# A change to a kernel

A Trainium2 kernel in Tile. Each change is traced through the code before it is run; then its result is given, and at the end why.

## The inputs

From the reference program:

~~~python
D_MODEL = 1024
BATCH = 1
SEQ = 2048
DEPTH = 2
GRID_W = 64
CTX_LEN = 256
D_MIX = D_MODEL
W_F = D_MIX // 4
W_ATT = D_MIX // 4
W_CONV = D_MIX // 4
W_POOL = D_MIX // 4
HEAD_DIM = 64
N_HEADS = W_ATT // HEAD_DIM
N_KV_HEADS = N_HEADS // 2
GQA = N_HEADS // N_KV_HEADS
KV_DIM = N_KV_HEADS * HEAD_DIM
ATT_SCALE = HEAD_DIM ** -0.5
ROPE_FREQS = HEAD_DIM // 4
ROPE_THETA = 10000.0
Q_BLOCK = 128
F_HEADS = 4
F_DIM = W_F // F_HEADS
CONV_W = 3
POOL_WINDOWS = (2, 4, 8, 16)
POOL_DIM = W_POOL // len(POOL_WINDOWS)
EPS = 1e-6
SPLIT_WIDTHS = (W_ATT, KV_DIM, KV_DIM, W_ATT, W_F, W_F, W_CONV, W_CONV, W_CONV, W_CONV, W_POOL, W_POOL)
D_IN = sum(SPLIT_WIDTHS)
kernel_name = "hymba_style_parallel_hybrid_dit"
_drawn_inputs = setup_inputs
def setup_inputs(seed: int = 0) -> dict:
    key = jax.random.key(seed)
    ks = jax.random.split(key, 20)
    f32 = jnp.float32
    nrm = lambda k, shape: jax.random.normal(k, shape, f32)
    return {
        "x": nrm(ks[0], (BATCH, SEQ, D_MODEL)),
        "c": nrm(ks[1], (BATCH, D_MODEL)),
        "ctx": nrm(ks[2], (BATCH, CTX_LEN, D_MODEL)),
        "c_ctx": nrm(ks[3], (D_MODEL,)),
        "w_mod": nrm(ks[4], (DEPTH, D_MODEL, 3 * D_MODEL)) * (0.5 * D_MODEL ** -0.5),
        "b_mod": nrm(ks[5], (DEPTH, 3 * D_MODEL)) * 0.02,
        "norm_g": 1.0 + 0.05 * nrm(ks[6], (DEPTH, D_MODEL)),
        "w_in": nrm(ks[7], (DEPTH, D_MODEL, D_IN)) * D_MODEL ** -0.5,
        "q_gain": 1.0 + 0.05 * nrm(ks[8], (DEPTH, HEAD_DIM)),
        "k_gain": 1.0 + 0.05 * nrm(ks[9], (DEPTH, HEAD_DIM)),
        "w_fourier": nrm(ks[10], (DEPTH, W_F, W_F)) * W_F ** -0.5,
        "conv_w": nrm(ks[11], (DEPTH, CONV_W, W_CONV)) * CONV_W ** -0.5,
        "conv_b": nrm(ks[12], (DEPTH, W_CONV)) * 0.02,
        "pool_w": nrm(ks[13], (DEPTH, len(POOL_WINDOWS), POOL_DIM, POOL_DIM)) * POOL_DIM ** -0.5,
        "pool_scale": 1.0 + 0.1 * nrm(ks[14], (DEPTH, W_POOL)),
        "w_out": nrm(ks[15], (DEPTH, D_MIX, D_MODEL)) * D_MIX ** -0.5,
    }
def setup_inputs(seed=0):
    import zlib
    import numpy as np
    out = dict(_drawn_inputs(seed))
    spreads = {}
    factors = {'ctx': 8.0,
     'c_ctx': 8.0,
     'b_mod': 2.788,
     'q_gain': 8.0,
     'k_gain': 8.0,
     'conv_b': 8.0,
     'pool_scale': 4.677}
    for name, (base, spread) in spreads.items():
        noise = np.random.default_rng([zlib.crc32(name.encode()), seed]).standard_normal(out[name].shape)
        drawn = base * np.exp(spread * noise) if base else spread * noise
        out[name] = __import__('jax').numpy.asarray(drawn.astype(out[name].dtype))
    for name, factor in factors.items():
        out[name] = (out[name] * factor).astype(out[name].dtype)
    return out
~~~

## The kernel

This version passes the check below. Parts that the changes do not touch are left out, as marked.

~~~python
import math
from contextlib import ExitStack
import numpy as np
import concourse.bass as bass
import concourse.tile as tile
from concourse import bass_isa, mybir
from concourse._compat import with_exitstack
F32 = mybir.dt.float32
F32R = mybir.dt.float32r
F16 = mybir.dt.float16
BF16 = mybir.dt.bfloat16
ACTF = mybir.ActivationFunctionType
# ... lines 13 to 17 left out
D = 1024
KC = 8
NCTX = 256
SEQ = 2048
G = NCTX + SEQ
EPS = 1e-6
BLK = [(0, 256)] + [(256 + 512 * i, 512) for i in range(4)]
Q0, K0, V0, ZA, UF, ZF, BC, CC, HC, ZC, UP, ZP = 0, 2, 3, 4, 6, 8, 10, 12, 14, 16, 18, 20
MO_F, MO_C, MO_P, MO_A = 0, 2, 4, 6
Z_F, Z_A, Z_C, Z_P = 0, 2, 4, 6
MIX_ROWS = [0, 1, 4, 5, 6, 7, 2, 3]
R_C, R_L, L_ROWS = 0, 16, 42
R_G, R_BM, R_CW, R_CB, R_PS = 0, 8, 32, 38, 40
# ... lines 31 to 34 left out
TINY = 1e-30
SMALL = 1e-17
@with_exitstack
def hybrid_kernel(ctx: ExitStack, tc: tile.TileContext, T, out):
    nc = tc.nc
    PE, ACT, DVE, POOL, SP = nc.tensor, nc.scalar, nc.vector, nc.gpsimd, nc.sync
# ... lines 41 to 45 left out
    wsp_p = pool("wsp", 6)
    mod_p = pool("mod", 2)
    sm = pool("sm", 3)
# ... lines 49 to 56 left out
    st_bank, mx_bank, pv_bank, fl_bank = (ring(t) for t in ("st", "mx", "pv", "fl"))
    tok_bank, aux_bank, gate_bank = ring("st", "pv"), ring("mx", "fl"), ring("st", "fl")
    def big(shape, dt, name):
        return slot.tile(shape, dt, tag="s", name=name)
    def wst(shape, dt, name):
        return wst_p.tile(shape, dt, tag="wst", name=name)
    mixd = tc.dram_tile([8, 128, G], F32, name="mixd")
    zd = tc.dram_tile([8, 128, G], F32, name="zd")
    qd = tc.dram_tile([18, 128, 4, 192], F16, name="qd")
    kd = tc.dram_tile([18, 128, 256], F16, name="kd")
    vd = tc.dram_tile([18, 128, 128], F32, name="vd")
    ud = tc.dram_tile([2, 18, 128, 128], F32, name="ud")
    xd = tc.dram_tile([G, D], F32, name="xd")
    id32 = const.tile([128, 128], F32, name="id32")
    SP.dma_start(out=id32, in_=T["k_id"])
    nvec = R_L + DEPTH * L_ROWS
    vrow = big([nvec, 128], F32, "vrow")
    SP.dma_start(out=vrow, in_=T["vecs"])
    id16 = const.tile([128, 128], F16, name="id16")
    DVE.tensor_copy(out=id16, in_=id32)
# ... lines 77 to 84 left out
    PE.transpose(out=pst[:, 0:nvec], in_=vrow, identity=id32[0:nvec, 0:nvec])
    DVE.tensor_copy(out=vec, in_=pst[:, 0:nvec])
# ... lines 87 to 89 left out
    ACT.copy(out=sc[:, :, 0:2], in_=sc32)
    DVE.tensor_tensor(out=sc[:, :, 2:4], in0=sc32, in1=sc[:, :, 0:2].bitcast(F32), op=ALU.subtract)
    gain = const.tile([128, DEPTH, 4, 64], F32, name="gain")
    edge = const.tile([128, 2, 16], F32, name="edge")
    invw = const.tile([128, 2], F32, name="invw")
    cd = const.tile([128, 2, 128], F32, name="cd")
    def col(L, r, n=1):
        o = R_L + L * L_ROWS + r
        return vec[:, o:o + n]
    def absmax(src, name="am"):
        mx = sm.tile([128, 1], F32, tag="mx", name="mx")
        DVE.tensor_reduce(out=mx, in_=src, axis=AX.X, op=ALU.max, apply_absolute_value=True)
        am = sm.tile([128, 1], F32, tag="am", name=name)
        POOL.partition_all_reduce(am, mx, 128, RED.absmax)
        return am
    def root(sumsq):
        q = sm.tile([128, 1], F32, tag="am", name="q")
        POOL.partition_all_reduce(q, sumsq, 128, RED.max)
# ... lines 108 to 115 stand in the diff
        return s, inv
    def split_scaled(src, s, hi, lo):
        ACT.activation(out=hi, in_=src, func=ACTF.Copy, scale=s)
        DVE.scalar_tensor_tensor(out=lo, in0=src, scalar=s, in1=hi, op0=ALU.mult, op1=ALU.subtract)
    modT = {}
    def modulate(L, c, bank, tp, wide=256):
        if L not in modT:
            modT[L] = mod_p.tile([128, 24, 2], F32, tag="modT", name="modT")
        o = bank()
        late = []
        def product(k, f, hi, lo):
            a = slice(f, f + wide)
            PE.matmul(out=o[0:4, a], lhsT=sc[:, k, :], rhs=hi, start=(k == 0 and f == 0), stop=False, skip_group_check=True)
            PE.matmul(out=o[0:2, a], lhsT=sc[:, k, 0:2], rhs=lo, start=False, stop=(k == KC - 1), skip_group_check=True)
        for i in range(KC // 2):
            w = (big if wide == 512 else wst)([128, 2, 512], F32, "wm")
            SP.dma_start(out=w, in_=T["w_mod"][L, c, i].rearrange("p (k f) -> p k f", k=2))
            for j in range(2):
                k = 2 * i + j
                for f in range(0, 512, wide):
                    a = slice(f, f + wide)
                    hi = tp.tile([128, wide], F32R, tag="hi", name="wmh")
                    ACT.copy(out=hi, in_=w[:, j, a])
                    lo = tp.tile([128, wide], F32R, tag="lo", name="wml")
                    DVE.tensor_tensor(out=lo, in0=w[:, j, a], in1=hi.bitcast(F32), op=ALU.subtract)
                    if late:
                        product(*late.pop())
# ... lines 143 to 149 stand in the diff
            PE.transpose(out=pt[:, j, :], in_=row[:, j * 128:(j + 1) * 128], identity=id32[0:4, 0:4])
        m = modT[L][:, 4 * c:4 * c + 4, :]
        DVE.tensor_tensor(out=m, in0=pt[:, :, 0:2], in1=col(L, R_BM + 4 * c, 4).unsqueeze(2).to_broadcast([128, 4, 2]), op=ALU.add)
        DVE.tensor_tensor(out=m, in0=pt[:, :, 2:4], in1=m, op=ALU.add)
    aff = {}
    def affine(L):
        m = modT[L]
        ab = mod_p.tile([128, 2, KC, 2], F32, tag="ab", name="ab")
        t = sm.tile([128, KC, 2], F32, tag="abt", name="abt")
        DVE.scalar_tensor_tensor(out=ab[:, 0], in0=m[:, 8:16, :], scalar=1.0,
                                 in1=col(L, R_G, 8).unsqueeze(2).to_broadcast([128, KC, 2]), op0=ALU.add, op1=ALU.mult)
        u = sm.tile([128, KC, 2], F32, tag="abu", name="abu")
        DVE.scalar_tensor_tensor(out=t, in0=ab[:, 0], scalar=-1.0, in1=ab[:, 0], op0=ALU.mult, op1=ALU.max)
        DVE.scalar_tensor_tensor(out=u, in0=m[:, 0:8, :], scalar=-1.0, in1=m[:, 0:8, :], op0=ALU.mult, op1=ALU.max)
        DVE.scalar_tensor_tensor(out=t, in0=t, scalar=32.0, in1=u, op0=ALU.mult, op1=ALU.add)
        am = absmax(t.rearrange("p k s -> p (k s)"))
        inv = mod_p.tile([128, 1], F32, tag="invh", name="invh")
        DVE.tensor_scalar(out=inv, in0=am, scalar1=TINY, scalar2=2.0 ** -14, op0=ALU.max, op1=ALU.mult)
        s = sm.tile([128, 1], F32, tag="sh", name="sh")
        DVE.reciprocal(s, inv)
        DVE.tensor_scalar(out=ab[:, 0], in0=ab[:, 0], scalar1=s, scalar2=None, op0=ALU.mult)
        DVE.tensor_scalar(out=ab[:, 1], in0=m[:, 0:8, :], scalar1=s, scalar2=None, op0=ALU.mult)
        aff[L] = (ab, inv)
    hT = {}
    def alloc_h(b):
        n = BLK[b][1]
        per = 2048 // n
        hT[b] = [[big([128, per, n], F16, f"h{b}{part}{i}") for i in range(KC // per)] for part in range(2)]
    def h_ap(b, part, k, t0, n, nk=1):
        per = 2048 // BLK[b][1]
        t = hT[b][part][k // per]
        return t[:, k % per, t0:t0 + n] if nk == 1 else t[:, k % per:k % per + nk, t0:t0 + n]
    def rms_scale(ss, n, count, tag):
        ms = sm.tile([128, 8], F32, tag=tag, name=tag)[:, 0:n]
# ... lines 184 to 221 stand in the diff
        ps = bank()[:, 0:n]
        for k in range(KC):
            for i, (wp, hp) in enumerate(PASSES):
                PE.matmul(out=ps, lhsT=w[:, wp, k, :], rhs=h_ap(b, hp, k, 0, n),
                          start=(k == 0 and i == 0), stop=(k == KC - 1 and i == 2))
            if k % 2:
                yield n
        return ps
    def tok_major(w, b):
        nt = BLK[b][1] // 128
        ps = tok_bank()[:, 0:nt * 128].rearrange("p (t f) -> p t f", f=128)
        for t in range(nt):
            for k in range(KC):
                for i, (wp, hp) in enumerate(PASSES):
                    PE.matmul(out=ps[:, t, :], lhsT=h_ap(b, hp, k, t * 128, 128), rhs=w[:, wp, k, :],
                              start=(k == 0 and i == 0), stop=(k == KC - 1 and i == 2))
        return ps
    stat = {}
    def track(L, o, spare):
        c = stat[L][1]
        ACT.activation(out=spare, in_=o, func=ACTF.Square, accum_out=stat[L][0][:, c:c + 1])
# ... lines 243 to 249 stand in the diff
        POOL.memset(zms, 0.0)
        vms = mod_p.tile([128, 8], F32, tag="vms", name="vms")
        POOL.memset(vms, 0.0)
        stat[L] = [mxs, 0, zms, 0, vms]
        def buf(name):
            return tp.tile([128, 512], F32, tag="s", name=name)
        def fourier_in(j, w, b):
            g0, n = BLK[b]
            ps = tok_major(w[0], b)
            u = buf("u")[:, 0:n].rearrange("p (t f) -> p t f", f=128)
            ACT.activation(out=u, in_=ps, func=ACTF.Copy, scale=w[1])
            SP.dma_start(out=ud[j, g0 // 128:(g0 + n) // 128].rearrange("t p f -> p t f"), in_=u)
        def values(w, b):
            g0, n = BLK[b]
            ps = tok_major(w[0], b)
# ... lines 265 to 271 stand in the diff
        DVE.tensor_scalar(out=gi, in0=gm, scalar1=TINY, scalar2=8.0 / 2.0 ** 14, op0=ALU.max, op1=ALU.mult)
        gs = sm.tile([128, 1], F32, tag="gs", name="gs")
        DVE.reciprocal(gs, gi)
        gk = sm.tile([128, 1], F32, tag="gk", name="gk")
        DVE.tensor_scalar(out=gk, in0=gm, scalar1=TINY, scalar2=LOGIT / 2.0 ** 14, op0=ALU.max, op1=ALU.mult)
        gq = tp.tile([128, 4, 64], F32, tag="gq", name="gq")
        DVE.tensor_scalar(out=gq[:, 0:2], in0=gain[:, L, 0:2], scalar1=gs, scalar2=None, op0=ALU.mult)
        DVE.tensor_scalar(out=gq[:, 2:4], in0=gain[:, L, 2:4], scalar1=gk, scalar2=None, op0=ALU.mult)
        def rope_table(b, key):
            i = 2 if key else 0
            if b == 0:
                return gq[:, i].unsqueeze(1).to_broadcast([128, 2, 64]), None
            tb = tp.tile([128, 2, 4, 64], F32, tag="rope", name="rope")
            t0 = (BLK[b][0] - NCTX) // 128
            SP.dma_start(out=tb, in_=T["k_rope"][:, :, t0:t0 + 4, :])
            for a in range(2):
                POOL.tensor_tensor(out=tb[:, a], in0=tb[:, a], in1=gq[:, i + a].unsqueeze(1).to_broadcast([128, 4, 64]), op=ALU.mult)
            return tb[:, 0], tb[:, 1]
        def heads(g, w, b, table):
            g0, n = BLK[b]
            nt = n // 128
            ps = tok_major(w[0], b)
            p4 = ps.rearrange("p t (h f) -> p t h f", h=2)
            sq = buf("sq")[:, 0:n]
            ACT.activation(out=sq.rearrange("p (t f) -> p t f", f=128), in_=ps, func=ACTF.Square, scale=w[1])
            ss = sm.tile([128, 8], F32, tag="ssq", name="ssq")[:, 0:2 * nt]
            DVE.tensor_reduce(out=ss, in_=sq.rearrange("p (a f) -> p a f", f=64), axis=AX.X, op=ALU.add)
            rs = rms_scale(ss, 2 * nt, 64, "rq")
            POOL.tensor_scalar(out=rs, in0=rs, scalar1=w[1], scalar2=1.0, op0=ALU.mult, op1=ALU.mult)
            q = buf("q")[:, 0:n]
            q4 = q.rearrange("p (t h f) -> p t h f", h=2, f=64)
            c, s = table
            DVE.tensor_tensor(out=q4, in0=p4, in1=c.unsqueeze(2).to_broadcast([128, nt, 2, 64]), op=ALU.mult)
            if s is not None:
                r = buf("r")[:, 0:n]
                r4 = r.rearrange("p (t h f) -> p t h f", h=2, f=64)
                for a in range(2):
                    DVE.tensor_tensor(out=r4[:, :, :, 32 * a:32 * a + 32], in0=p4[:, :, :, 32 - 32 * a:64 - 32 * a],
                                      in1=s[:, :, 32 * a:32 * a + 32].unsqueeze(2).to_broadcast([128, nt, 2, 32]), op=ALU.mult)
                POOL.tensor_tensor(out=q, in0=q, in1=r, op=ALU.add)
            q3 = q.rearrange("p (a f) -> p a f", f=64)
            DVE.tensor_tensor(out=q3, in0=q3, in1=rs.unsqueeze(2).to_broadcast([128, 2 * nt, 64]), op=ALU.mult)
            if g == K0:
                o = tp.tile([128, 4, 2, 2, 64], F16, tag="ko", name="ko")[:, 0:nt]
                oh = o[:, :, :, 0, :].rearrange("p t h f -> p (t h) f")
                ol = o[:, :, :, 1, :].rearrange("p t h f -> p (t h) f")
                ACT.copy(out=oh, in_=q3)
                POOL.tensor_tensor(out=ol, in0=q3, in1=oh, op=ALU.subtract)
                SP.dma_start(out=kd[g0 // 128:(g0 + n) // 128].rearrange("t p c -> p t c"),
                             in_=o.rearrange("p t h s f -> p t (h s f)"))
            else:
                o = tp.tile([128, 4, 2, 3, 64], F16, tag="qo", name="qo")[:, 0:nt]
                o3 = o.rearrange("p t h s f -> p (t h) s f")
                ACT.copy(out=o3[:, :, 0:2, :], in_=q3.unsqueeze(2).to_broadcast([128, 2 * nt, 2, 64]))
                POOL.tensor_tensor(out=o3[:, :, 2, :], in0=q3, in1=o3[:, :, 0, :], op=ALU.subtract)
# ... lines 327 to 350 stand in the diff
                z = tp.tile([128, 512], F32, tag="z", name="z")[:, 0:n]
                ACT.activation(out=z, in_=ps, func=ACTF.Silu, scale=iz)
                if row in (Z_A, Z_A + 1):
                    c = stat[L][3]
                    DVE.tensor_reduce(out=stat[L][2][:, c:c + 1], in_=z, axis=AX.X, op=ALU.max, apply_absolute_value=True)
                    stat[L][3] += 1
                SP.dma_start(out=zd[row, :, g0:g0 + n], in_=z)
    def local_groups(L, tp):
        blocks = layer_blocks(L)
        def ebuf(name):
            return tp.tile([128, 536], F32, tag="e", name=name)
# ... lines 362 to 373 left out
        for j in range(2):
# ... lines 375 to 377 left out
            tb = bb = None
            for b in blocks:
                g0, n = BLK[b]
                first, last = ends(b)
                pt, pb = tb, bb
                lo = 0 if first else -8
                hi = n if last else n - 8
# ... lines 385 to 387 left out
                ps = yield from feat_major(wc, b, fl_bank)
                c_sb = ebuf("c_sb")
                ACT.activation(out=c_sb[:, 0:n], in_=ps, func=ACTF.Copy, scale=ic)
                ps = yield from feat_major(wh, b, fl_bank)
                tb = ebuf("tb")
                DVE.scalar_tensor_tensor(out=tb[:, 16:16 + n], in0=ps, scalar=ih, in1=c_sb[:, 0:n], op0=ALU.mult, op1=ALU.mult)
                halo(tb, pt, b, 16)
                ps = yield from feat_major(wb, b, fl_bank)
                bb = ebuf("bb")
                ACT.activation(out=bb[:, 8:8 + n], in_=ps, func=ACTF.Copy, scale=ib)
# ... lines 398 to 411 stand in the diff
            POOL.memset(pw32, 0.0)
            for i in range(2):
                SP.dma_start(out=pw32[64 * i:64 * i + 64, 64 * i:64 * i + 64], in_=T["pool_w"][L, 2 * j + i])
            pw = tp.tile([128, 2, 128], F32R, tag="pw", name="pw")
            ACT.copy(out=pw[:, 0], in_=pw32)
            DVE.tensor_tensor(out=pw[:, 1], in0=pw32, in1=pw[:, 0].bitcast(F32), op=ALU.subtract)
            ub = None
            for b in blocks:
                g0, n = BLK[b]
                first, last = ends(b)
# ... lines 422 to 431 stand in the diff
                c0, c1 = 16 + lo, 16 + hi
                W = ebuf("W")
                def add(o, src, d, a, e, p0=0, p1=128):
                    POOL.tensor_tensor(out=o[p0:p1, a:e], in0=src[p0:p1, a - d[0]:e - d[0]], in1=src[p0:p1, a + d[1]:e + d[1]], op=ALU.add)
                A = ebuf("A")
                if j == 0:
                    add(W, ub, (1, 0), c0, c1, 0, 64)
                    add(A, ub, (1, 0), c0 - 1, c1 + 1, 64, 128)
                    add(W, A, (1, 1), c0, c1, 64, 128)
                else:
                    add(A, ub, (1, 0), c0 - 7, c1 + 7)
                    B = ebuf("B")
                    add(B, A, (1, 1), c0 - 6, c1 + 6)
                    add(W, B, (2, 2), c0, c1, 0, 64)
                    add(A, B, (2, 2), c0 - 4, c1 + 4, 64, 128)
                    add(W, A, (4, 4), c0, c1, 64, 128)
                if first:
# ... lines 449 to 470 stand in the diff
    def fourier(L, tp):
        def ub(shape, dt, name):
            return tp.tile(shape, dt, tag="u", name=name)
        wf = ub([128, 2, 256], F32, "wf")
        SP.dma_start(out=wf, in_=T["w_fourier"][L].rearrange("(j p) f -> p j f", p=128))
        wms = [tp.tile([128, 2, 2, 256], F32R, tag="wm", name=f"wm{i}") for i in range(2)]
        wm = lambda hl, cs, j, f: wms[hl][:, cs, j, 128 * f:128 * f + 128]
        for cs in range(2):
            for j in range(2):
                ps = mx_bank()[:, 0:256]
                PE.matmul(out=ps, lhsT=cd[:, cs, :], rhs=wf[:, j, :], start=True, stop=True)
                split_r((wms[0][:, cs, j, :], wms[1][:, cs, j, :]), ps)
        def dft(dst, terms, n):
            ps = mx_bank()[:, 0:256]
            k = 0
            for data, table in terms:
                for dp, tp_ in ((0, 0), (0, 1), (1, 0)):
                    PE.matmul(out=ps, lhsT=data[:, dp, :], rhs=table[:, tp_, :], start=(k == 0), stop=(k == 3 * len(terms) - 1))
                    k += 1
            split_r(dst, ps)
        c = math.cos(math.pi / 4)
        c1, c3 = math.cos(math.pi / 8), math.cos(3 * math.pi / 8)
        pq = {}
# ... lines 494 to 500 stand in the diff
            ee, ab_ = us
            def tt(o, a, b_, op, eng=DVE):
                eng.tensor_tensor(out=o, in0=a, in1=b_, op=op)
            def stt(o, a, s, b_, op1):
                DVE.scalar_tensor_tensor(out=o, in0=a, scalar=s, in1=b_, op0=ALU.mult, op1=op1)
            AD, SU = ALU.add, ALU.subtract
            tt(oo[:, 1:8], us[0][:, 1:8], us[1][:, 7:0:-1], SU)
            tt(ee[:, 1:8], us[0][:, 1:8], us[1][:, 7:0:-1], AD, POOL)
            tt(oo[:, 0], us[0][:, 0], us[1][:, 0], SU)
# ... lines 510 to 517 left out
            Dp = lambda i: cd_[:, 3 + i]
            b0, b1, e4, o4 = ee[:, 0], oo[:, 0], ee[:, 4], oo[:, 4]
            X = lambda i: tmp[:, i]
            tr, ti = {}, {}
            def piece(name):
# ... lines 523 to 529 stand in the diff
                split_r((trd[:, 0], trd[:, 1]), tr[k])
                terms = [(trd, tab[:, :, 128:384])]
                if k in ti:
                    tid = tp.tile([128, 2, 128], F32R, tag="td", name="tid")
                    split_r((tid[:, 0], tid[:, 1]), ti[k])
                    terms.append((tid, tab[:, :, 0:256]))
                if k % 4 == 0:
                    for hl in range(2):
                        pq[j, k // 4, hl] = big([128, 4, 256], F32R, "pq") if k < 8 else tp.tile([128, 1, 256], F32R, tag=f"pq8{j}{hl}", name="pq8")
# ... lines 539 to 592 left out
        if L == 0:
# ... lines 594 to 598 left out
            tab = ub([128, 2, 2, 256], F32R, "tabc")
            split_r((tab[:, 0], tab[:, 1]), tab32)
            pqs = [ub([128, 2, 2, 256], F32R, f"pqc{i}") for i in range(2)]
            for j in range(2):
                for k in range(2):
                    t32 = tp.tile([128, 128], F32, tag="t32", name="t32")
                    DVE.tensor_tensor(out=t32, in0=uc[:, j, 0, :], in1=uc[:, j, 1, :], op=ALU.subtract if k else ALU.add)
                    td = tp.tile([128, 2, 128], F32R, tag="td", name="td")
                    split_r((td[:, 0], td[:, 1]), t32)
                    dft((pqs[0][:, j, k, :], pqs[1][:, j, k, :]), [(td, tab[:, :, k, :])], 256)
            for f in range(2):
                e, osb = mix_channels(wm, f, lambda hl, j, s: pqs[hl][:, j, :, 128 * s:128 * s + 128], 2, tp)
# ... lines 611 to 648 left out
        osb = tp.tile([128, 4, 128], F32, tag="osb", name="osb")[:, 0:nk]
        ACT.copy(out=osb, in_=part(1))
# ... lines 651 to 656 left out
        DVE.tensor_copy(out=vinv, in_=vi)
        vmk = mod_p.tile([128, 1], F32, tag="vmk", name="vmk")
        DVE.tensor_copy(out=vmk, in_=vm)
# ... lines 660 to 692 left out
    class Head:
        def __init__(self, L, kvs, b, h, tp):
            self.L, self.kvs, self.b, self.h, self.tp = L, kvs, b, h, tp
        def front(self):
            b, h, tp, kvs = self.b, self.h, self.tp, self.kvs
            g0, n = BLK[b]
            nt = n // 128
# ... lines 700 to 702 left out
            pt = mx_bank(F16)
# ... lines 704 to 719 left out
            pt = mx_bank(F16)
# ... lines 721 to 730 left out
        def main(self):
            b, h, tp, V = self.b, self.h, self.tp, self.kvs["V"]
            n = BLK[b][1]
            nt = n // 128
# ... lines 735 to 768 left out
        def back(self, o32):
            L, b, h, tp, acc = self.L, self.b, self.h, self.tp, self.acc
            g0, n = BLK[b]
            nt = n // 128
            if h % 2 == 0:
                o32[0] = tp.tile([128, 4, 128], F32, tag="o32", name="o32")[:, 0:nt]
            o = o32[0]
            rc = sm.tile([128, 4], F32, tag="rc", name="rc")[:, 0:nt]
            DVE.reciprocal(rc, acc[:, :, 64])
# ... lines 778 to 783 stand in the diff
                SP.dma_start(out=zt, in_=zd[Z_A + j, :, g0:g0 + n])
                pt = mx_bank()
                for t in range(nt):
                    PE.transpose(out=pt[:, t * 128:(t + 1) * 128], in_=o[:, t, :], identity=id32)
                DVE.tensor_tensor(out=zt, in0=pt[:, 0:n], in1=zt, op=ALU.mult)
                SP.dma_start(out=mixd[MO_A + j, :, g0:g0 + n], in_=zt)
    def attention(heads):
        o32 = [None]
        for _ in heads[0].front():
            pass
        for i, hd in enumerate(heads):
            ahead = heads[i + 1].front() if i + 1 < len(heads) else iter(())
# ... lines 796 to 807 stand in the diff
        zm = absmax(zms)
        q = sm.tile([128, 1], F32, tag="mx", name="q")
        DVE.tensor_reduce(out=q, in_=mxs, axis=AX.X, op=ALU.max)
        mm = root(q)
        m = sm.tile([128, 1], F32, tag="mm", name="mm")
        DVE.tensor_tensor(out=m, in0=zm, in1=kvs["vm"], op=ALU.mult)
        DVE.tensor_tensor(out=m, in0=m, in1=mm, op=ALU.max)
        fs, fi = scales(m, 2.0 ** 14, "f", SMALL)
        f = mod_p.tile([128, 1], F32, tag="f", name="f")
        DVE.tensor_copy(out=f, in_=fs)
        fm["f"] = f
        s, wi = fm["wo"]
        for k in MIX_ROWS:
            st = wst([128, 1024], F32, "wst")
# ... lines 822 to 825 left out
        fm["inv"] = mod_p.tile([128, 1], F32, tag="oinvk", name="oinvk")
        DVE.tensor_tensor(out=fm["inv"], in0=fi, in1=wi, op=ALU.mult)
    def out_scale(L):
        del wo[:]
        wmx = sm.tile([128, 8], F32, tag="wmx", name="wmx")
        for k in range(KC):
            st = wst([128, 1024], F32, "wst")
# ... lines 833 to 835 left out
        DVE.tensor_reduce(out=q, in_=wmx, axis=AX.X, op=ALU.max)
        m = root(q)
        wi = mod_p.tile([128, 1], F32, tag="woi", name="woi")
        DVE.tensor_scalar(out=wi, in0=m, scalar1=SMALL, scalar2=2.0 ** -14, op0=ALU.max, op1=ALU.mult)
# ... lines 840 to 844 left out
        DVE.tensor_tensor(out=dg, in0=id32.unsqueeze(1).to_broadcast([128, 8, 128]),
                          in1=modT[L][:, 16:24, s_].unsqueeze(2).to_broadcast([128, 8, 128]), op=ALU.mult)
        g = tp.tile([128, 1024], F32, tag="gate", name="gate")
        for half in range(2):
# ... lines 849 to 852 left out
    def source(L, tok):
        if L > 0:
            return xd[tok:tok + 128]
        return T["ctx"][tok:tok + 128] if tok < NCTX else T["x"][tok - NCTX:tok - NCTX + 128]
    def project(L, blocks, tp):
        f = fm["f"]
        toks = [BLK[b][0] + t * 128 for b in blocks for t in range(BLK[b][1] // 128)]
        def load(tok):
            mx = tp.tile([128, 8, 128], F32, tag="mix", name="mix")
            SP.dma_start(out=mx, in_=mixd[:, :, tok:tok + 128].rearrange("c p t -> p c t"))
            xt = tp.tile([128, D], F32, tag="x", name="xt")
            SP.dma_start(out=xt, in_=source(L, tok))
            ml = tp.tile([128, 2, 8, 128], F16, tag="ml", name="ml")
            split_scaled(mx, f, ml[:, 0], ml[:, 1])
            return xt, ml
        for i, tok in enumerate(toks):
# ... lines 869 to 872 left out
            if i == 0:
                ahead = load(tok)
            xt, ml = ahead
            if i + 1 < len(toks):
                ahead = load(toks[i + 1])
# ... lines 878 to 890 left out
    def steps(gen, n):
        for _ in range(n):
            if next(gen, 0) == 0:
                return
    def chain(*gens):
        for g in gens:
            yield from g
    SP.dma_start(out=gain, in_=T["gains"].partition_broadcast(128))
    SP.dma_start(out=edge, in_=T["k_edge"])
# ... lines 900 to 923 stand in the diff
            steps(gen, 1)
            for j, (g, n) in enumerate(others):
                k = n * (i + 1) // total
                steps(g, k - done[j])
                done[j] = k
        for g, _ in others:
            steps(g, 1 << 30)
    for L in range(DEPTH):
# ... lines 932 to 948 stand in the diff
            out_scale(L)
            att = attention([Head(L, kvs, b, h, ap) for b in blocks for h in range(4)])
            early = blocks[:-2]
            n = sum(4 * (2 if b == 0 else 18) for b in early)
            spread(att, [(fill, 8 * 4 * nb - 8)], n)
        with ExitStack() as st:
            tp = TagPool(st, tc, f"p{L}", {"mix": 1, "ml": 2, "ot": 1, "gate": 1, "x": 2})
            project_setup(L, kvs)
            steps(att, 12)
            spread(att, [(project(L, early, tp), sum(BLK[b][1] // 16 for b in early))], 2 * 72 - 12)
            steps(att, 1)
            right.close()
# ... lines 961 to 976 stand in the diff
        self.p = {k: st.enter_context(tc.tile_pool(name=f"{name}_{k}", bufs=n, side=side, reuse_waits="tile")) for k, n in bufs.items()}
    def tile(self, shape, dt, tag, name):
        return self.p[tag].tile(shape, dt, tag=tag, name=name)
def _constants():
# ... lines 981 to 983 left out
    inv = (f4(10000.0) ** (-np.arange(16, dtype=f4) / f4(16))).astype(f4)
    pos = np.arange(SEQ)
    row = ((pos // 64).astype(f4)[:, None] * inv).astype(f8)
# ... lines 987 to 1012 left out
    invw = np.zeros((128, 2))
    for i, w in enumerate((2, 4, 8, 16)):
        j, r = i // 2, slice(64 * (i % 2), 64 * (i % 2) + 64)
        left, right = w // 2, w - 1 - w // 2
        invw[r, j] = 1.0 / w
# ... lines 1018 to 1023 left out
def kernel(**inputs):
# ... lines 1025 to 1035 left out
    for L in range(DEPTH):
# ... lines 1037 to 1051 left out
    arrays, T = {}, {}
    for name, v in ins.items():
        v = np.ascontiguousarray(v)
        arrays[f"in_{name}_dram"] = v
        T[name] = nc.dram_tensor(f"in_{name}_dram", v.shape, mybir.dt.from_np(v.dtype), kind="ExternalInput").ap()
# ... lines 1057 to 1061 left out
~~~

## The check

Each version is built for the chip and then run in the instruction-level simulator with its race detector on. The run must end, and the outputs must be finite and agree with the reference within bounds. A version can fail by a data race, a semaphore race, a deadlock, NaN or inf, wrong values, a read of memory that it has not written, or a refusal by the build. The simulator fills memory that was never written with NaN and refuses most reads of bytes that still belong to an earlier tile. Tile gives a tile its slot at its first write; tiles of one tag take their slots in the order in which the code first writes them, while other ready work may be reordered; a deadlock over slots is found when the kernel is built.

## Change 1, to the kernel above

~~~diff
--- before.py
+++ after.py
@@ -108,8 +108,9 @@
         r = sm.tile([128, 1], F32, tag="root", name="root")
         POOL.tensor_tensor(out=r, in0=q, in1=ph_, op=ALU.pow)
         return r
-    def scales(am, top, tag, floor=TINY):
-        inv = sm.tile([128, 1], F32, tag=tag + "i", name=tag + "i")
+    def scales(am, top, tag, floor=TINY, inv=None):
+        if inv is None:
+            inv = sm.tile([128, 1], F32, tag=tag + "i", name=tag + "i")
         DVE.tensor_scalar(out=inv, in0=am, scalar1=floor, scalar2=1.0 / top, op0=ALU.max, op1=ALU.mult)
         s = sm.tile([128, 1], F32, tag=tag + "s", name=tag + "s")
         DVE.reciprocal(s, inv)
@@ -143,7 +144,7 @@
                     late.append((k, f, hi, lo))
             yield
         product(*late.pop())
-        row = big([4, 512], F32, "row") if wide == 512 else tp.tile([4, 512], F32, tag="row", name="row")
+        row = tp.tile([4, 512], F32, tag="row", name="row")
         DVE.tensor_copy(out=row, in_=o[0:4])
         pt = bank()[:, 0:16].rearrange("p (g r) -> p g r", r=4)
         for j in range(4):
@@ -184,38 +185,54 @@
         POOL.tensor_scalar(out=ms, in0=ss, scalar1=1.0 / count, scalar2=EPS, op0=ALU.mult, op1=ALU.add)
         POOL.tensor_tensor(out=ms, in0=ms, in1=nh[:, 0:n], op=ALU.pow)
         return ms
-    def prep_tile(L, b, t, xt, tmp, psum):
-        ab, _ = aff[L]
+    def prep(L, b, tp, psum):
         s = 1 if b == 0 else 0
-        xn = tmp.tile([128, D], F32, tag="xn", name="xn")
-        ss = sm.tile([128, 1], F32, tag="ss", name="ss")
-        ACT.activation(out=xn, in_=xt, func=ACTF.Square, accum_out=ss)
-        rstd = rms_scale(ss, 1, D, "rx")
-        ACT.activation(out=xn, in_=xt, func=ACTF.Copy, scale=rstd)
-        for half in range(2):
-            pt = psum()
-            for j in range(4):
-                k = 4 * half + j
-                PE.transpose(out=pt[:, j * 128:(j + 1) * 128], in_=xn[:, k * 128:(k + 1) * 128], identity=id32)
-            h32 = tmp.tile([128, 4, 128], F32, tag="h32", name="h32")
-            for j in range(4):
-                k = 4 * half + j
-                DVE.tensor_scalar(out=h32[:, j, :], in0=pt[:, j * 128:(j + 1) * 128], scalar1=ab[:, 0, k, s:s + 1],
-                                  scalar2=ab[:, 1, k, s:s + 1], op0=ALU.mult, op1=ALU.add)
-            hi = h_ap(b, 0, 4 * half, t * 128, 128, 4)
-            ACT.copy(out=hi, in_=h32)
-            POOL.tensor_tensor(out=h_ap(b, 1, 4 * half, t * 128, 128, 4), in0=h32, in1=hi, op=ALU.subtract)
-    def load_w(L, g):
+        g0, n = BLK[b]
+        def load(t):
+            xt = tp.tile([128, D], F32, tag="x", name="xt")
+            ACT.dma_start(out=xt, in_=source(L, g0 + t * 128))
+            return xt
+        ahead = load(0)
+        for t in range(n // 128):
+            xt = ahead
+            if (t + 1) * 128 < n:
+                ahead = load(t + 1)
+            xn = tp.tile([128, D], F32, tag="xn", name="xn")
+            ss = sm.tile([128, 1], F32, tag="ss", name="ss")
+            ACT.activation(out=xn, in_=xt, func=ACTF.Square, accum_out=ss)
+            rstd = rms_scale(ss, 1, D, "rx")
+            ACT.activation(out=xn, in_=xt, func=ACTF.Copy, scale=rstd)
+            yield
+            if t == 0:
+                alloc_h(b)
+            for half in range(2):
+                pt = psum()
+                for j in range(4):
+                    k = 4 * half + j
+                    PE.transpose(out=pt[:, j * 128:(j + 1) * 128], in_=xn[:, k * 128:(k + 1) * 128], identity=id32)
+                h32 = tp.tile([128, 4, 128], F32, tag="h32", name="h32")
+                for j in range(4):
+                    k = 4 * half + j
+                    DVE.tensor_scalar(out=h32[:, j, :], in0=pt[:, j * 128:(j + 1) * 128], scalar1=aff[L][0][:, 0, k, s:s + 1],
+                                      scalar2=aff[L][0][:, 1, k, s:s + 1], op0=ALU.mult, op1=ALU.add)
+                hi = h_ap(b, 0, 4 * half, t * 128, 128, 4)
+                ACT.copy(out=hi, in_=h32)
+                POOL.tensor_tensor(out=h_ap(b, 1, 4 * half, t * 128, 128, 4), in0=h32, in1=hi, op=ALU.subtract)
+    def load_w(L, g, spare=False):
         st = wst([128, 1024], F32, "wst")
         SP.dma_start(out=st, in_=T["w_in"][L, g])
-        w = wsp_p.tile([128, 2, KC, 128], F16, tag="w", name="w")
+        w = big([128, 2, KC, 128], F16, "w") if spare else wsp_p.tile([128, 2, KC, 128], F16, tag="w", name="w")
         sq = sm.tile([128, 1], F32, tag="mx", name="sq")
         ACT.activation(out=w[:, 0].rearrange("p k f -> p (k f)").bitcast(BF16), in_=st, func=ACTF.Square, accum_out=sq)
-        s, m = scales(root(sq), 2.0 ** 14, "w", SMALL)
+        inv = (mod_p if spare else wsp_p).tile([128, 1], F32, tag="winv", name="winv")
+        s, _ = scales(root(sq), 2.0 ** 14, "w", SMALL, inv)
         split_scaled(st, s, w[:, 0].rearrange("p k f -> p (k f)"), w[:, 1].rearrange("p k f -> p (k f)"))
-        inv = wsp_p.tile([128, 1], F32, tag="winv", name="winv")
-        DVE.tensor_tensor(out=inv, in0=m, in1=aff[L][1], op=ALU.mult)
+        if L in aff:
+            unscale(L, inv)
         return w, inv
+    def unscale(L, inv):
+        DVE.tensor_tensor(out=inv, in0=inv, in1=aff[L][1], op=ALU.mult)
+    TOKEN_W = (UF, UF + 1, K0, V0, Q0, Q0 + 1)
     PASSES = ((0, 0), (1, 0), (0, 1))
     def feat_major(w, b, bank):
         n = BLK[b][1]
@@ -243,7 +260,7 @@
         stat[L][1] += 1
     def layer_blocks(L):
         return list(range(5)) if L == 0 else list(range(1, 5))
-    def token_groups(L, tp):
+    def token_groups(L, tp, ws):
         mxs = mod_p.tile([128, 80], F32, tag="mxs", name="mxs")
         POOL.memset(mxs, 0.0)
         zms = mod_p.tile([128, 16], F32, tag="zms", name="zms")
@@ -265,7 +282,7 @@
             v = buf("vr")[:, 0:n]
             ACT.activation(out=v.rearrange("p (t f) -> p t f", f=128), in_=ps, func=ACTF.Copy, scale=w[1])
             DVE.tensor_reduce(out=vms[:, b:b + 1], in_=v, axis=AX.X, op=ALU.max, apply_absolute_value=True)
-            SP.dma_start(out=vd[g0 // 128:(g0 + n) // 128].rearrange("t p f -> p t f"), in_=v.rearrange("p (t f) -> p t f", f=128))
+            ACT.dma_start(out=vd[g0 // 128:(g0 + n) // 128].rearrange("t p f -> p t f"), in_=v.rearrange("p (t f) -> p t f", f=128))
         gm = sm.tile([128, 1], F32, tag="gm", name="gm")
         DVE.tensor_reduce(out=gm, in_=gain[:, L, 0, :], axis=AX.X, op=ALU.max, apply_absolute_value=True)
         gi = sm.tile([128, 1], F32, tag="gi", name="gi")
@@ -327,24 +344,31 @@
                 h0 = 2 * (g - Q0)
                 SP.dma_start(out=qd[g0 // 128:(g0 + n) // 128, :, h0:h0 + 2, :].rearrange("t p h c -> p t (h c)"),
                              in_=o.rearrange("p t h s f -> p t (h s f)"))
-        wu = [load_w(L, UF), load_w(L, UF + 1)]
-        wv, wk = load_w(L, V0), load_w(L, K0)
-        wq = [load_w(L, Q0), load_w(L, Q0 + 1)]
+        ws = ws + [load_w(L, g) for g in TOKEN_W[len(ws):]]
+        wu, (wk, wv), wq = ws[0:2], ws[2:4], ws[4:6]
         def block(b):
             on = b in layer_blocks(L)
             if on:
                 for j in range(2):
+                    yield
                     fourier_in(j, wu[j], b)
-            heads(K0, wk, b, rope_table(b, True))
+            table = rope_table(b, True)
+            yield
+            heads(K0, wk, b, table)
+            yield
             values(wv, b)
             if on:
                 table = rope_table(b, False)
                 for j in range(2):
+                    yield
                     heads(Q0 + j, wq[j], b, table)
         return block
     def gate_groups(L, tp):
-        for row, g in enumerate((ZF, ZF + 1, ZA, ZA + 1, ZC, ZC + 1, ZP, ZP + 1)):
-            wz, iz = load_w(L, g)
+        groups = (ZF, ZF + 1, ZA, ZA + 1, ZC, ZC + 1, ZP, ZP + 1)
+        ws = [load_w(L, g, i < 2) for i, g in enumerate(groups[0:2])]
+        for row, g in enumerate(groups):
+            ws += [load_w(L, g) for g in groups[row + 2:row + 3]]
+            wz, iz = ws[row]
             for b in layer_blocks(L):
                 g0, n = BLK[b]
                 ps = yield from feat_major(wz, b, gate_bank)
@@ -398,14 +422,48 @@
                 halo(bb, pb, b, 8)
                 y = ebuf("y")[:, 0:w]
                 c0 = 16 + lo
-                POOL.tensor_scalar(out=y, in0=tb[:, c0:c0 + w], scalar1=col(L, R_CW + 2 + j), scalar2=col(L, R_CB + j),
-                                   op0=ALU.mult, op1=ALU.add)
+                ACT.activation(out=y, in_=tb[:, c0:c0 + w], func=ACTF.Identity, scale=col(L, R_CW + 2 + j), bias=col(L, R_CB + j))
                 DVE.scalar_tensor_tensor(out=y, in0=tb[:, c0 - 1:c0 - 1 + w], scalar=col(L, R_CW + j), in1=y, op0=ALU.mult, op1=ALU.add)
                 DVE.scalar_tensor_tensor(out=y, in0=tb[:, c0 + 1:c0 + 1 + w], scalar=col(L, R_CW + 4 + j), in1=y, op0=ALU.mult, op1=ALU.add)
                 POOL.tensor_tensor(out=y, in0=y, in1=bb[:, 8 + lo:8 + hi], op=ALU.mult)
                 POOL.tensor_tensor(out=y, in0=y, in1=z, op=ALU.mult)
                 track(L, y, z)
                 SP.dma_start(out=mixd[MO_C + j, :, g0 + lo:g0 + hi], in_=y)
+        late = []
+        def differences(j, W, ub, z, w, c0):
+            DVE.scalar_tensor_tensor(out=W[:, c0:c0 + w], in0=W[:, c0:c0 + w], scalar=invw[:, j:j + 1], in1=ub[:, c0:c0 + w],
+                                     op0=ALU.mult, op1=ALU.subtract)
+            dh = tp.tile([128, 520], F32R, tag="dh", name="dh")
+            dl = tp.tile([128, 520], F32R, tag="dl", name="dl")
+            ACT.copy(out=dh[:, 0:w], in_=W[:, c0:c0 + w])
+            DVE.tensor_tensor(out=dl[:, 0:w], in0=W[:, c0:c0 + w], in1=dh[:, 0:w].bitcast(F32), op=ALU.subtract)
+            return dh, dl
+        def mixed(j, pw, d, z, w, g):
+            dh, dl = d
+            o = ebuf("o")[:, 0:w]
+            for a, e in ((0, min(w, 512)), (512, w)):
+                if e <= a:
+                    continue
+                ps = fl_bank()[:, 0:e - a]
+                PE.matmul(out=ps, lhsT=pw[:, 0], rhs=dh[:, a:e], start=True, stop=False)
+                PE.matmul(out=ps, lhsT=pw[:, 1], rhs=dh[:, a:e], start=False, stop=False)
+                PE.matmul(out=ps, lhsT=pw[:, 0], rhs=dl[:, a:e], start=False, stop=True)
+                DVE.scalar_tensor_tensor(out=o[:, a:e], in0=ps, scalar=col(L, R_PS + j), in1=z[:, a:e], op0=ALU.mult, op1=ALU.mult)
+            track(L, o, z)
+            SP.dma_start(out=mixd[MO_P + j, :, g:g + w], in_=o)
+        def finish(p, stage):
+            if stage == 0:
+                z = ebuf("zp")[:, 0:p["w"]]
+                SP.dma_start(out=z, in_=zd[Z_P + p["j"], :, p["g"]:p["g"] + p["w"]])
+                p["z"] = z
+                p["d"] = differences(p["j"], p["W"], p["ub"], z, p["w"], p["c0"])
+            else:
+                mixed(p["j"], p["pw"], p["d"], p["z"], p["w"], p["g"])
+        def due(step):
+            while late and late[0][0] <= step:
+                _, p, stage = late.pop(0)
+                finish(p, stage)
+        step = 0
         for j in range(2):
             wu, iu = load_w(L, UP + j)
             pw32 = tp.tile([128, 128], F32, tag="pw32", name="pw32")
@@ -422,10 +480,15 @@
                 pu = ub
                 lo = 0 if first else -8
                 hi = n if last else n - 8
-                w = hi - lo
-                z = ebuf("zp")[:, 0:w]
-                SP.dma_start(out=z, in_=zd[Z_P + j, :, g0 + lo:g0 + hi])
-                ps = yield from feat_major(wu, b, fl_bank)
+                gen = feat_major(wu, b, fl_bank)
+                for _ in range(KC // 2):
+                    yield next(gen)
+                    step += 1
+                    due(step)
+                try:
+                    next(gen)
+                except StopIteration as e:
+                    ps = e.value
                 ub = ebuf("ub")
                 ACT.activation(out=ub[:, 16:16 + n], in_=ps, func=ACTF.Copy, scale=iu)
                 halo(ub, pu, b, 16)
@@ -449,22 +512,14 @@
                     POOL.tensor_tensor(out=W[:, c0:c0 + 8], in0=W[:, c0:c0 + 8], in1=edge[:, j, 0:8], op=ALU.mult)
                 if last:
                     POOL.tensor_tensor(out=W[:, c1 - 8:c1], in0=W[:, c1 - 8:c1], in1=edge[:, j, 8:16], op=ALU.mult)
-                DVE.scalar_tensor_tensor(out=W[:, c0:c1], in0=W[:, c0:c1], scalar=invw[:, j:j + 1], in1=ub[:, c0:c1], op0=ALU.mult, op1=ALU.subtract)
-                dh = tp.tile([128, 520], F32R, tag="dh", name="dh")
-                dl = tp.tile([128, 520], F32R, tag="dl", name="dl")
-                ACT.copy(out=dh[:, 0:w], in_=W[:, c0:c1])
-                DVE.tensor_tensor(out=dl[:, 0:w], in0=W[:, c0:c1], in1=dh[:, 0:w].bitcast(F32), op=ALU.subtract)
-                o = ebuf("o")[:, 0:w]
-                for a, e in ((0, min(w, 512)), (512, w)):
-                    if e <= a:
-                        continue
-                    ps = fl_bank()[:, 0:e - a]
-                    PE.matmul(out=ps, lhsT=pw[:, 0], rhs=dh[:, a:e], start=True, stop=False)
-                    PE.matmul(out=ps, lhsT=pw[:, 1], rhs=dh[:, a:e], start=False, stop=False)
-                    PE.matmul(out=ps, lhsT=pw[:, 0], rhs=dl[:, a:e], start=False, stop=True)
-                    DVE.scalar_tensor_tensor(out=o[:, a:e], in0=ps, scalar=col(L, R_PS + j), in1=z[:, a:e], op0=ALU.mult, op1=ALU.mult)
-                track(L, o, z)
-                SP.dma_start(out=mixd[MO_P + j, :, g0 + lo:g0 + hi], in_=o)
+                p = {"j": j, "pw": pw, "W": W, "ub": ub, "g": g0 + lo, "w": hi - lo, "c0": c0}
+                late.append((step + 5, p, 0))
+                late.append((step + 7, p, 1))
+                late.sort(key=lambda e: e[0])
+        while late:
+            yield 1
+            step += 1
+            due(step)
     def split_r(dst, src, act_in=None):
         ACT.copy(out=dst[0], in_=src)
         DVE.tensor_tensor(out=dst[1], in0=src, in1=dst[0].bitcast(F32), op=ALU.subtract)
@@ -494,7 +549,7 @@
         for j in range(2):
             us = [ub([128, 8, 128], F32, f"u{j}{i}") for i in range(2)]
             for i in range(2):
-                SP.dma_start(out=us[i], in_=ud[j, 2 + 8 * i:10 + 8 * i].rearrange("t p f -> p t f"))
+                ACT.dma_start(out=us[i], in_=ud[j, 2 + 8 * i:10 + 8 * i].rearrange("t p f -> p t f"))
             oo = ub([128, 8, 128], F32, "oo")
             cd_ = ub([128, 8, 128], F32, "cd_")
             tmp = ub([128, 8, 128], F32, "ftmp")
@@ -523,7 +578,7 @@
                 return tp.tile([128, 128], F32, tag="t32", name=name)
             def emit(k):
                 dtab = tp.tile([128, 384], F32, tag="dtab", name="dtab")
-                SP.dma_start(out=dtab, in_=T["k_dft"][k])
+                ACT.dma_start(out=dtab, in_=T["k_dft"][k])
                 tab = tp.tile([128, 2, 384], F32R, tag="tab", name="tab")
                 split_r((tab[:, 0], tab[:, 1]), dtab)
                 trd = tp.tile([128, 2, 128], F32R, tag="td", name="trd")
@@ -778,6 +833,11 @@
             DVE.tensor_scalar(out=rc, in0=rc, scalar1=self.kvs["vinv"], scalar2=None, op0=ALU.mult)
             POOL.tensor_tensor(out=acc[:, :, 0:64], in0=acc[:, :, 0:64], in1=acc[:, :, 66:130], op=ALU.add)
             DVE.tensor_tensor(out=o[:, :, h % 2 * 64:h % 2 * 64 + 64], in0=acc[:, :, 0:64], in1=rc.unsqueeze(2).to_broadcast([128, nt, 64]), op=ALU.mult)
+        def close(self, o32):
+            b, h, tp = self.b, self.h, self.tp
+            g0, n = BLK[b]
+            nt = n // 128
+            o = o32[0]
             if h % 2:
                 j = h // 2
                 zt = tp.tile([128, 512], F32, tag="zt", name="zt")[:, 0:n]
@@ -796,12 +856,15 @@
             for j, _ in enumerate(hd.main()):
                 if j == 1 and i:
                     heads[i - 1].back(o32)
+                if j == (1 if heads[i].b == 0 else 3) and i:
+                    heads[i - 1].close(o32)
                 if j % 3 == 0:
                     next(ahead, 0)
                 yield
             for _ in ahead:
                 pass
         heads[-1].back(o32)
+        heads[-1].close(o32)
     wo, gate, fm = [], {}, {}
     def project_setup(L, kvs):
         mxs, _, zms, _, _ = stat[L]
@@ -900,24 +963,26 @@
     SP.dma_start(out=invw, in_=T["k_invw"])
     SP.dma_start(out=cd, in_=T["k_cd"])
     TOKEN = {"s": 4, "ko": 1, "qo": 1, "rope": 1, "gq": 1}
-    def prep(L, b, tp, psum):
-        alloc_h(b)
-        g0, n = BLK[b]
-        for t in range(n // 128):
-            xt = tp.tile([128, D], F32, tag="x", name="xt")
-            SP.dma_start(out=xt, in_=source(L, g0 + t * 128))
-            prep_tile(L, b, t, xt, tp, psum)
     with ExitStack() as st:
-        tp = TagPool(st, tc, "s0", {**TOKEN, "x": 4, "xn": 2, "h32": 2, "hi": 2, "lo": 2})
-        for _ in chain(*(modulate(0, c, aux_bank, tp, 512) for c in range(4))):
-            pass
+        tp = TagPool(st, tc, "s0", {**TOKEN, "x": 4, "xn": 2, "h32": 2, "hi": 2, "lo": 2, "row": 1})
+        ws = []
+        ahead = prep(0, 0, tp, aux_bank)
+        for c in range(4):
+            for _ in modulate(0, c, aux_bank, tp, 512):
+                pass
+            ws += [load_w(0, g) for g in TOKEN_W[c:c + 1]]
+            if c == 1:
+                steps(ahead, 1)
         affine(0)
-        prep(0, 0, tp, aux_bank)
-        block = token_groups(0, tp)
+        for w in ws:
+            unscale(0, w[1])
+        steps(ahead, 9)
+        block = token_groups(0, tp, ws)
         for b in range(5):
-            if b + 1 < 5:
-                prep(0, b + 1, tp, aux_bank)
-            block(b)
+            ahead = prep(0, b + 1, tp, aux_bank) if b + 1 < 5 else iter(())
+            for _ in block(b):
+                steps(ahead, 1)
+            steps(ahead, 9)
     def spread(gen, others, total):
         done = [0] * len(others)
         for i in range(total):
@@ -932,17 +997,21 @@
         blocks = layer_blocks(L)
         nb = len(blocks)
         with ExitStack() as st:
-            tags = {"u": 5, "wm": 2, "t32": 3, "td": 3, "osb": 1, "dtab": 1, "tab": 1, "pq800": 1, "pq801": 1, "pq810": 1, "pq811": 1, "z": 2}
-            tags.update({"row": 1, "hi": 2, "lo": 2} if L == 0 else {"dtab": 2, "tab": 2, "td": 4})
+            tags = {"row": 1, "hi": 2, "lo": 2} if L == 0 else {}
+            tags.update({"u": 5, "wm": 2, "t32": 3, "td": 3, "osb": 1, "dtab": 1, "tab": 1, "pq800": 1, "pq801": 1, "pq810": 1, "pq811": 1, "z": 2})
+            if L:
+                tags.update({"dtab": 2, "tab": 2, "td": 4})
             fp = TagPool(st, tc, f"f{L}", tags)
             mods = chain(*(modulate(i, c, pv_bank, fp) for i, c in ([(0, 4), (0, 5)] + [(1, c) for c in range(6)] if L == 0 else [])))
-            spread(gate_groups(L, fp), [(fourier(L, fp), 30), (mods, 40)], 8 * 4 * nb + 1)
+            gates = gate_groups(L, fp)
+            steps(gates, 1)
+            spread(gates, [(fourier(L, fp), 30), (mods, 40)], 8 * 4 * nb + 1 - 1)
             if L == 0:
                 affine(1)
         right = ExitStack()
         ap = TagPool(right, tc, f"a{L}", {"qb": 2, "o32": 1, "qhh": 2, "qlm": 2, "p32": 2, "ph": 3, "pl": 3, "acc": 1, "zt": 2}, "right")
         with ExitStack() as st:
-            lp = TagPool(st, tc, f"l{L}", {"e": 9, "pw32": 1, "pw": 1, "dh": 1, "dl": 1})
+            lp = TagPool(st, tc, f"l{L}", {"e": 10, "pw32": 1, "pw": 2, "dh": 1, "dl": 1})
             fill = local_groups(L, lp)
             steps(fill, 2 * 4)
             kvs = keys_values(L, ap)
@@ -961,16 +1030,19 @@
             late = project(L, blocks[-2:], tp)
             if L + 1 < DEPTH:
                 with ExitStack() as st2:
-                    sp = TagPool(st2, tc, f"s{L + 1}", {**TOKEN, "s": 3, "x": 2, "xn": 1, "h32": 1}, "right")
-                    block = token_groups(L + 1, sp)
+                    sp = TagPool(st2, tc, f"s{L + 1}", {**TOKEN, "s": 2, "x": 2, "xn": 1, "h32": 2}, "right")
+                    block = token_groups(L + 1, sp, [])
+                    for b in range(2):
+                        for _ in prep(L + 1, b, sp, mx_bank):
+                            steps(late, 4)
                     for b in range(5):
-                        prep(L + 1, b, sp, mx_bank)
-                        if b == 2:
+                        ahead = prep(L + 1, b + 2, sp, mx_bank) if b + 2 < 5 else iter(())
+                        for _ in block(b):
+                            steps(ahead, 1)
+                            steps(late, 8)
+                        steps(ahead, 9)
+                        if b == 0:
                             steps(late, 1 << 30)
-                        steps(late, 16)
-                        if b:
-                            block(b - 1)
-                    block(4)
             steps(late, 1 << 30)
 class TagPool:
     def __init__(self, st, tc, name, bufs, side=None):
~~~

### Trace

1. Hunks in order.
- `scales`: optional `inv` target.
- `modulate`: `row` always from `tp`, tag "row".
- `prep_tile` merged into generator `prep`; x loads on ACT, one tile ahead; `load_w` gains `spare`, `unscale`, `TOKEN_W`.
- `token_groups` takes `ws`; `vd` store on ACT; `block` becomes a generator.
- `gate_groups`: two spare weights (`big`, `mod_p` "winv"), prefetch two ahead.
- conv: `y` by ACT Identity; pool tail deferred through `late`; tags "e", "dh", "dl", "pw".
- `fourier`: two loads on ACT.
- `Head.close` split from `back`; tags "o32" (1), "zt".
- Layer 0 setup reordered; s0 gains "row".
- f-pool tag order; l-pool "e" 10, "pw" 2.
- Layer 1 setup: "s" 2, "h32" 2; `prep`, `block`, `project` interleaved anew.

2. `scales`/`load_w`. `inv` is written by the tensor_scalar in `scales`, then scaled in place by `unscale`. In layer 0, `load_w(0, g)` runs for c = 0..3 before `affine(0)`, so `0 in aff` is false; `for w in ws: unscale(0, w[1])` applies the factor once. The two q weights load after `affine(0)` and are unscaled inside. `affine(1)` precedes every layer-1 `load_w`. `TOKEN_W` = (UF, UF+1, K0, V0, Q0, Q0+1) matches `wu, (wk, wv), wq`. Six "w" and six "winv" tiles fit `wsp` 6.

3. Layer 0 `prep`. `steps` stops when `next(gen, 0) == 0`; a bare yield gives None, so it goes on. The first step, at c == 1, stops at the yield before any `aff[L]` read. `steps(ahead, 9)` finishes block 0 after `affine(0)`. For n = 512, `prep` has 4 yields; `block` has 6, plus the 9. Each h is complete before its block. "x" holds `xt` and `ahead`: 2 live, 2 slots in s1.

4. `gate_groups`. `ws[0:2]` spare: "winv" in `mod_p`, 2 slots, both used; released when rows 0 and 1 end, before the next layer asks. Row r appends `groups[r+2]`; rows 6, 7 append nothing; `ws[row]` is right. The `big` total depends on left-out lines.

5. Conv `y`. Identity computes `scale*in + bias` with two [128,1] fp32 pointers, the same formula as before. The Trainium skill, "ScalarE: Activation LUTs", allows per-partition pointer scale and bias.

6. Deferred pool tail. `feat_major` yields at k = 1,3,5,7, four times; the fifth `next` returns `ps`. Block i ends at step 4(i+1) = s. Stage 0 is due at s+5 (first step of block i+2), stage 1 at s+7. "dh": P0 written step 9, read by `mixed` step 11; P1 written step 13. One slot suffices. "e" at j = 1, step 9: live `ub0, W0, ub1, W1`, plus `zp0`, `o0` at 11, then `ub2, W, A, B`; about 8 at most against 10. `pw` of j = 0 is last read 7 steps into j = 1; 2 slots cover it. PSUM: stage 1 falls on the third step of a block, with `feat_major`'s group open; `mixed` takes up to two more `fl_bank` tiles (w = 520 for a last block), evacuated in turn. The ring size is left out. `W` and `ub` are only read after `halo`; values unchanged. The tail loop drains `late`.

7. `close`. It reads `o32[0]`, set in `back` at even h. `close(i-1)` comes at j = 3 (or 1 after `back` for b = 0); the next even `back` that replaces `o32[0]` comes one head later. From `18` and `2` steps per head, both indices are reached. Closed.

8. "s" with 2 slots. In `heads`: `sq` slot 1, read by the reduce; `q` slot 2; `r` takes `sq`'s slot after the reduce, which needs nothing later. No cycle.

9. Layer 1 setup: does `prep(1, b)` read `xd` after `project` writes it? `source(1, tok)` is `xd[tok:tok+128]`. For L = 0, `early` = blocks 0,1,2, finished earlier; `late` projects blocks 3 (tokens 1280..1791) and 4 (1792..2303), 8 tiles. The step count `BLK[b][1] // 16` gives 8 steps per tile; the old `steps(late, 16)` at b = 0, 1 gives 32, one block, and agrees. So `late` has about 64 steps.
- First loop: `prep(1,0)` 2 yields, `prep(1,1)` 4 yields, 4 steps each: 24 steps, 3 tiles.
- b = 0: `ahead` = prep(2), tokens 768..1279, written early. For L+1 = 1, `on` is false for b = 0, 2 yields: 16 steps, total 40; then `steps(late, 1 << 30)` drains all.
- b = 1: prep(3); b = 2: prep(4); both after the drain.
Every `xd` read is traced after its write.

10. Do `hT` slots or pools conflict there? `block(b)` reads `hT[b]`: 0, 1 from the first loop, b+2 finished by `steps(ahead, 9)`. New overlap: h0, h1, h2 are allocated while `project` still holds `wo`; the old code held only h1 and h2 at b == 2 before draining, with `block(0)`, the last reader of h0, already traced. The h of blocks 1 to 4 stay live for the gates in both versions. `token_groups(1)` is called at the same place as before. `mx_bank` tiles in `prep` open and close between yields.

11. Space. s1: "s" drops 2 KiB, "h32" gains 2 KiB: even. s0: "row" adds 2 KiB. l-pool: one "e" 536·4 = 2144 B plus "pw" 2·128·4 = 1024 B, 3168 B more beside `ap`. The total cannot be formed from the printed lines. In the f phase two more `big` tiles of 4096 B live beside 18 h tiles and `pq`; the slot count is left out.

12. ACT DMAs. Plain fp32 copies without cast; the Trainium skill, "DMA: Bandwidth & Descriptors", makes ACT an HWDGE queue like SP. Tile places the waits. The `ud` loads wait on SP stores traced earlier; `dtab` loads wait for the previous `split_r`, traced earlier. `steps(gates, 1)` only moves one gate step first; the last `spread` loop drains others. Gates for L = 0: 8·5·4 = 160 yields, 1 + 160 steps, so the final evacuation runs.

13. Weighing. No fault is certain. Possible, in order met: space in s0 or the l-pool, a slot deadlock in `big` or the `fl` ring, all resting on left-out lines. The riskiest new access is the `xd` read of `prep(1,3)`, closed by `if b == 0: steps(late, 1 << 30)`. The forecast is a pass.

Verdict before the run: it passes the check (chance of passing: 66 in 100).

### Result

The version passed the check.

## Why change 1 passed

A near version produced NaN or inf:

~~~text
NonfiniteError: mixd_87 has 1024 nan elements, 0.78125%
~~~

From that version to this one:

~~~diff
--- before.py
+++ after.py
@@ -518,5 +518,5 @@
                 late.sort(key=lambda e: e[0])
         while late:
-            yield 0
+            yield 1
             step += 1
             due(step)
~~~

The weak place is the new tail loop of `local_groups`, `while late: yield 1; step += 1; due(step)`. The rule is in the code: `steps` returns as soon as `next(gen, 0) == 0`, so a yielded 0 reads as exhaustion. At the tail, `late` holds four entries, with s the last block's step: the previous block's stages due at s+1 and s+3, and the last block's stages at s+5 and s+7. The tail needs 7 yields, and `fill` is never stepped after `spread(att, [(fill, ...)], n)`. With `yield 1`, the final `steps(g, 1 << 30)` runs all 7.

With `yield 0`, each call of `steps` advances the tail once. The printed `feat_major` calls give 8·4·nb yields before the tail, exactly the `2 * 4` plus `8 * 4 * nb - 8` steps asked for, so only the final `steps(g, 1 << 30)` reaches the tail, and it returns at the first 0. The generator is abandoned with the `mixed` calls of the last two blocks pending. Their stores into `mixd[MO_P + 1]` are never traced, and the simulator's NaN fill remains.

The message fits. `load` in `project` reads 8·128·128 = 131072 elements, and 1024 is 0.78125% of that, or 128 partitions × 8 tokens of one channel. The missing stores start at `g0 + lo` with `lo = -8`: tokens 1272..1783 for block 3 and 1784..2303 for block 4. So the tile of tokens 1152..1279, the first one loaded that meets the gap, lacks exactly 8 columns. That is likely the failing read; the message does not name the tile. On a chip (not run) the read would return stale DRAM.

The trace in hindsight. Step 6 decided it: "The tail loop drains `late`" is true, but it was asserted without naming `yield 1`, although step 3 had noted that `steps` stops on 0. The sentinel was never tested against this yield.

Step 6 is false in "`W` and `ub` are only read after `halo`". `W` is written by `add` and the `edge` products after `halo`, and `differences` rewrites it in place at stage 0. The result does not change, because the old code made the same writes in the same order.

Step 9 rested on an inferred 8 steps per `project` tile. Steps 4, 6, 7, 10 and 11 rested on left-out lines (`big` slots, `fl` ring, `main` yields, space). The pass settles space and slot deadlock for the build.

To carry over. When work is deferred into a generator's tail, check every yielded value against the driver's stop sentinel (`next(gen, 0) == 0`). Confirm that the last call that steps the generator runs it until the pending list is empty.
